# A change to a kernel

A Trainium2 kernel in Tile. Each change is traced through the code before it is run; then its result is given, and at the end why.

## The inputs

From the reference program:

~~~python
D_MODEL = 1024
BATCH = 1
SEQ = 2048
DEPTH = 1
CONV_CH = 512
CONV_WIDTH = 31
N_HEADS = 8
N_KV_HEADS = 2
HEAD_DIM = 64
WINDOW = 128
ATTN_BLOCK = 128
N_GROUPS = 4
EXPERTS_PER_GROUP = 8
N_EXPERTS = N_GROUPS * EXPERTS_PER_GROUP
EXPERT_TOP_K = 2
D_FF_EXPERT = 512
MOE_BLOCK = 128
NORM_EPS = 1e-6
Q_DIM = N_HEADS * HEAD_DIM
KV_DIM = N_KV_HEADS * HEAD_DIM
IN_COLS = 2 * CONV_CH + Q_DIM + 2 * KV_DIM + 2 * D_MODEL
kernel_name = "hybrid_conv_swa_sink_alibi_hiermoe"
_drawn_inputs = setup_inputs
def setup_inputs(seed: int = 0) -> dict:
    key = jax.random.key(seed)
    ks = jax.random.split(key, 24)
    f32 = jnp.float32
    def nrm(k, shape, scale):
        return jax.random.normal(k, shape, f32) * scale
    L = DEPTH
    return {
        "x": jax.random.normal(ks[0], (BATCH, SEQ, D_MODEL), f32),
        "g_mix": 1.0 + nrm(ks[1], (L, D_MODEL), 0.02),
        "w_in": nrm(ks[2], (L, D_MODEL, IN_COLS), D_MODEL ** -0.5),
        "w_dw": nrm(ks[3], (L, CONV_WIDTH, 1, CONV_CH), CONV_WIDTH ** -0.5),
        "b_dw": nrm(ks[4], (L, CONV_CH), 0.02),
        "ln_conv_g": 1.0 + nrm(ks[5], (L, CONV_CH), 0.02),
        "ln_conv_b": nrm(ks[6], (L, CONV_CH), 0.02),
        "sinks": nrm(ks[7], (L, N_HEADS), 0.5),
        "w_conv_out": nrm(ks[8], (L, CONV_CH, D_MODEL), CONV_CH ** -0.5),
        "w_attn_out": nrm(ks[9], (L, Q_DIM, D_MODEL), Q_DIM ** -0.5),
        "w_out": nrm(ks[10], (L, D_MODEL, D_MODEL), D_MODEL ** -0.5),
        "g_ffn": 1.0 + nrm(ks[11], (L, D_MODEL), 0.02),
        "w_group": nrm(ks[12], (L, D_MODEL, N_GROUPS), D_MODEL ** -0.5),
        "b_group": nrm(ks[13], (L, N_GROUPS), 0.01),
        "w_expert": nrm(ks[14], (L, D_MODEL, N_EXPERTS), D_MODEL ** -0.5),
        "b_expert": nrm(ks[15], (L, N_EXPERTS), 0.01),
        "w_gate": nrm(ks[16], (L, N_EXPERTS, D_MODEL, D_FF_EXPERT), D_MODEL ** -0.5),
        "w_up": nrm(ks[17], (L, N_EXPERTS, D_MODEL, D_FF_EXPERT), D_MODEL ** -0.5),
        "w_down": nrm(ks[18], (L, N_EXPERTS, D_FF_EXPERT, D_MODEL), D_FF_EXPERT ** -0.5),
        "g_final": 1.0 + nrm(ks[19], (D_MODEL,), 0.02),
    }
def setup_inputs(seed=0):
    import zlib
    import numpy as np
    out = dict(_drawn_inputs(seed))
    spreads = {}
    factors = {'g_mix': 3.146,
     'ln_conv_g': 10.199,
     'ln_conv_b': 11.262,
     'sinks': 37.742,
     'b_group': 24.378,
     'b_expert': 18.337,
     'g_final': 8.059,
     'b_dw': 6.489,
     'g_ffn': 4.526}
    for name, (base, spread) in spreads.items():
        noise = np.random.default_rng([zlib.crc32(name.encode()), seed]).standard_normal(out[name].shape)
        drawn = base * np.exp(spread * noise) if base else spread * noise
        out[name] = __import__('jax').numpy.asarray(drawn.astype(out[name].dtype))
    for name, factor in factors.items():
        out[name] = (out[name] * factor).astype(out[name].dtype)
    return out
~~~

## The kernel

This version passes the check below.

~~~python
from contextlib import ExitStack
import concourse.bass as bass
import concourse.tile as tile
from concourse import mybir
from concourse._compat import with_exitstack
from concourse.masks import make_identity
F32 = mybir.dt.float32
F32R = mybir.dt.float32r
BF16 = mybir.dt.bfloat16
I32 = mybir.dt.int32
AF = mybir.ActivationFunctionType
OP = mybir.AluOpType
AX = mybir.AxisListType
ENG = mybir.EngineType
PSUM = bass.MemoryType.PSUM
T, D = 2048, 1024
CC, CW = 512, 31
NH, HD, WIN = 8, 64, 128
NG, EG, NE = 4, 8, 32
FF = 512
EPS = 1e-6
TC = 512
NCH = T // TC
NT = TC // 128
RAW, WBUF, AHEAD = 5, 17, 5
FIXED = 2
NBMAX = T // 128
KD = D // 128
BIG = 1.0e30
def _f(ap):
    return ap.bitcast(F32)
def rsqrt(nc, pool, x, shape, scale, tag):
    V = nc.vector
    v = pool.tile(shape, F32, name=tag + "v")
    V.tensor_scalar(v, x, scale, EPS, op0=OP.mult, op1=OP.add)
    r = pool.tile(shape, F32, name=tag + "r")
    nc.scalar.activation(r, v, AF.Sqrt)
    V.reciprocal(r, r)
    V.tensor_tensor(v, v, r, OP.mult)
    V.tensor_tensor(v, v, r, OP.mult)
    V.tensor_scalar(v, v, -0.5, 1.5, op0=OP.mult, op1=OP.add)
    V.tensor_tensor(r, r, v, OP.mult)
    return r
class Dense:
    def __init__(self, tc, ctx, con, a, d):
        self.tc, self.nc, self.con, self.a, self.d = tc, tc.nc, con, a, d
        ec = ctx.enter_context
        self.xn = ec(tc.tile_pool(name="xn", bufs=1))
        self.gm = ec(tc.tile_pool(name="gm", bufs=24))
        self.raw = ec(tc.tile_pool(name="draw", bufs=3))
        self.whi = ec(tc.tile_pool(name="dwhi", bufs=3))
        self.wlo = ec(tc.tile_pool(name="dwlo", bufs=3))
        self.wk = ec(tc.tile_pool(name="dwk", bufs=1))
        self.sm = ec(tc.tile_pool(name="dsm", bufs=2))
        self.ps = ec(tc.tile_pool(name="dps", bufs=1, space=PSUM))
        wk = self.wk
        self.hist = wk.tile([128, 4, CW - 1], F32, name="hist")
        self.nc.vector.memset(self.hist, 0.0)
        self.khi, self.klo, self.vhi, self.vlo = [
            wk.tile([128, 128 + TC], F32R, name=n) for n in ("khi", "klo", "vhi", "vlo")]
        self.xhi, self.xlo = [self.xn.tile([128, KD, TC], F32R, name=n) for n in ("xhi", "xlo")]
        self.qhi, self.qlo = [wk.tile([128, 4, TC], F32R, name=n) for n in ("qhi", "qlo")]
    def unit(self, dt=F32):
        return self.gm.tile([128, CW - 1 + TC], dt, name="gm")
    def scratch(self):
        return self.wk.tile([128, TC], F32, name="sg", bufs=3)
    def mm(self):
        return self.ps.tile([128, 512], F32, name="mm", bufs=4)
    def tp(self):
        return self.ps.tile([128, 512], F32, name="tp", bufs=2)
    def split(self, hi, lo, src):
        self.nc.scalar.copy(hi, src)
        self.nc.vector.tensor_sub(lo, src, _f(hi))
    def weights(self, parts):
        raw = self.raw.tile([128, 1024], F32, name="raw")
        for dst, src in parts:
            self.nc.sync.dma_start(dst(raw), src)
        hi = self.whi.tile([128, 1024], F32R, name="whi")
        lo = self.wlo.tile([128, 1024], F32R, name="wlo")
        self.split(hi, lo, raw)
        return hi, lo
    def wcols(self, w, c0):
        src = w.rearrange("(k p) c -> p k c", p=128)[:, :, c0:c0 + 128]
        return self.weights([(lambda r: r.rearrange("p (k c) -> p k c", c=128), src)])
    def prod3(self, out, ws, xs):
        n = len(ws)
        for k in range(n):
            (wh, wl), (xh, xl) = ws[k], xs[k]
            for i, (w, x) in enumerate(((wh, xh), (wh, xl), (wl, xh))):
                self.nc.tensor.matmul(out, w, x, start=k == 0 and i == 0, stop=k == n - 1 and i == 2)
    def rstd(self, ss, n, cnt):
        return rsqrt(self.nc, self.sm, ss, [128, n], 1.0 / cnt, "rs")
    def norm_in(self, c):
        nc, con = self.nc, self.con
        for i in range(NT):
            x = self.wk.tile([128, D], F32, name="x", bufs=2)
            nc.sync.dma_start(x, self.a.x[c * TC + i * 128:c * TC + (i + 1) * 128, :])
            sq = self.scratch().bitcast(BF16)
            ss = self.sm.tile([128, 1], F32, name="ss")
            nc.scalar.activation(sq, x, AF.Square, accum_out=ss)
            rs = self.rstd(ss, 1, D)
            nc.vector.scalar_tensor_tensor(x, x, rs, con.gmix, op0=OP.mult, op1=OP.mult)
            for s in range(2):
                p = self.tp()
                for k in range(4):
                    nc.tensor.transpose(p[:, k * 128:(k + 1) * 128], x[:, (4 * s + k) * 128:(4 * s + k + 1) * 128],
                                        con.ident)
                dst = (slice(None), slice(4 * s, 4 * s + 4), slice(i * 128, (i + 1) * 128))
                self.split(self.xhi[dst], self.xlo[dst], p.rearrange("p (k t) -> p k t", t=128))
        self.xT = [(self.xhi[:, k, :], self.xlo[:, k, :]) for k in range(KD)]
    def proj(self, c0=None, w=None):
        if w is None:
            w = self.wcols(self.a.w_in, c0)
        hi, lo = w
        p = self.mm()
        self.prod3(p, [(hi[:, k * 128:(k + 1) * 128], lo[:, k * 128:(k + 1) * 128]) for k in range(KD)], self.xT)
        return p
    def conv_in(self, c, t):
        nc = self.nc
        pg = self.proj(CC + t * 128)
        sg = self.scratch()
        nc.scalar.activation(sg, pg, AF.Sigmoid)
        self.behind(self.CONV_STEP)
        pa = self.proj(t * 128)
        v = self.unit()
        nc.gpsimd.tensor_copy(v[:, 0:CW - 1], self.hist[:, t, :])
        nc.vector.tensor_mul(v[:, CW - 1:], pa, sg)
        nc.gpsimd.tensor_copy(self.hist[:, t, :], v[:, TC:])
        self.behind(self.CONV_STEP)
        if t == 0:
            self.acc = []
        self.bg.append(self.conv(t, v))
    CONV_STEP = 5
    def behind(self, n):
        while n and self.bg:
            try:
                next(self.bg[0])
                n -= 1
            except StopIteration:
                self.bg.pop(0)
    def qkv(self, c):
        nc, con = self.nc, self.con
        win = self.a.w_in.rearrange("(k p) c -> p k c", p=128)
        q0 = 2 * CC
        if c:
            for t in (self.khi, self.klo, self.vhi, self.vlo):
                nc.scalar.copy(t[:, 0:128], _f(t[:, TC:]))
        p = self.proj(q0 + 512)
        self.split(self.khi[:, 128:], self.klo[:, 128:], p)
        self.behind(self.CONV_STEP)
        p = self.proj(q0 + 640)
        vc = self.scratch()
        nc.scalar.copy(vc, p)
        pv = self.tp()
        for i in range(NT):
            nc.tensor.transpose(pv[:, i * 128:(i + 1) * 128], vc[:, i * 128:(i + 1) * 128], con.ident)
        self.split(self.vhi[:, 128:], self.vlo[:, 128:], pv)
        self.behind(self.CONV_STEP)
        for j in range(4):
            parts = []
            for s in range(2):
                cs = q0 + (j + 4 * s) * HD
                parts.append((lambda r, s=s: r.rearrange("p (k c) -> p k c", c=128)[:, :, s * HD:(s + 1) * HD],
                              win[:, :, cs:cs + HD]))
            p = self.proj(w=self.weights(parts))
            nc.scalar.activation(self.qhi[:, j, :], p, AF.Copy, scale=HD ** -0.5)
            nc.vector.scalar_tensor_tensor(self.qlo[:, j, :], p, HD ** -0.5, _f(self.qhi[:, j, :]),
                                           op0=OP.mult, op1=OP.subtract)
            self.behind(self.CONV_STEP)
    def conv(self, t, v):
        nc, con = self.nc, self.con
        a = self.unit()[:, :TC]
        self.acc.append(a)
        nc.vector.tensor_scalar(a, v[:, 0:TC], con.cw[:, t, 0:1], con.cw[:, t, CW:CW + 1], op0=OP.mult, op1=OP.add)
        yield
        for j in range(1, CW):
            nc.vector.scalar_tensor_tensor(a, v[:, j:j + TC], con.cw[:, t, j:j + 1], a, op0=OP.mult, op1=OP.add)
            yield
    def conv_norm(self, c):
        nc, con = self.nc, self.con
        pm = self.mm()
        for t in range(4):
            nc.tensor.matmul(pm, con.mean, self.acc[t], start=t == 0, stop=t == 3)
        for t in range(4):
            nc.vector.tensor_sub(self.acc[t], self.acc[t], pm)
        pv = self.mm()
        for t in range(4):
            sq = self.scratch()
            nc.scalar.activation(sq, self.acc[t], AF.Square)
            nc.tensor.matmul(pv, con.mean, sq, start=t == 0, stop=t == 3)
        rs, t2 = self.scratch(), self.scratch()
        nc.scalar.activation(rs, pv, AF.Sqrt, bias=con.eps)
        nc.vector.reciprocal(rs, rs)
        nc.scalar.activation(t2, rs, AF.Square)
        nc.vector.scalar_tensor_tensor(t2, pv, EPS, t2, op0=OP.add, op1=OP.mult)
        nc.vector.tensor_scalar(t2, t2, -0.5, 1.5, op0=OP.mult, op1=OP.add)
        nc.vector.tensor_mul(rs, rs, t2)
        self.y = []
        for t in range(4):
            a = self.acc[t]
            nc.vector.tensor_mul(a, a, rs)
            nc.scalar.activation(a, a, AF.Silu, bias=con.cw[:, t, CW + 2:CW + 3], scale=con.cw[:, t, CW + 1:CW + 2])
            hi, lo = self.unit(F32R)[:, :TC], self.unit(F32R)[:, :TC]
            self.split(hi, lo, a)
            self.y.append((hi, lo))
    def gate(self, j):
        g = []
        for s in range(2):
            p = self.proj(2 * CC + 768 + s * D + j * 128)
            t = self.unit()[:, :TC]
            self.nc.scalar.activation(t, p, AF.Sigmoid)
            g.append(t)
            self.behind(self.CONV_STEP)
        self.gates.append(g)
    def attend(self, c, n, kv):
        nc, con, wk, sm = self.nc, self.con, self.wk, self.sm
        first = c == 0 and n == 0
        k0 = 128 if first else 0
        ps_ = slice(64 * kv, 64 * kv + 64)
        qs = slice(n * 128, n * 128 + 128)
        ks = slice(n * 128 + k0, n * 128 + 256)
        S = wk.tile([128, 4, 256], F32, name="h", bufs=NT)
        sink = con.sinks[:, kv * 4:kv * 4 + 4]
        m = sm.tile([128, 4], F32, name="m")
        for pair in range(2):
            p = self.ps.tile([128, 2, 256], F32, name="sc", bufs=2)
            for hh in range(2):
                j = pair * 2 + hh
                ops = ((self.qhi, self.khi), (self.qhi, self.klo), (self.qlo, self.khi))
                for i, (q, k) in enumerate(ops):
                    nc.tensor.matmul(p[:, hh, k0:], q[ps_, j, qs], k[ps_, ks], start=i == 0, stop=i == 2)
            for hh in range(2):
                j = pair * 2 + hh
                nc.vector.tensor_tensor_reduce(S[:, j, k0:], p[:, hh, k0:], con.bias[:, kv * 4 + j, k0:], 1.0,
                                               sink[:, j:j + 1], OP.add, OP.max, m[:, j:j + 1])
        nm = sm.tile([128, 4], F32, name="nm")
        nc.vector.tensor_scalar(nm, m, -1.0, None, op0=OP.mult)
        den = sm.tile([128, 4], F32, name="den")
        for j in range(4):
            nc.scalar.activation(S[:, j, k0:], S[:, j, k0:], AF.Exp, bias=nm[:, j:j + 1], accum_out=den[:, j:j + 1])
        es = sm.tile([128, 4], F32, name="es")
        nc.vector.tensor_tensor(es, sink, nm, OP.add)
        nc.scalar.activation(es, es, AF.Exp)
        nc.vector.tensor_tensor(den, den, es, OP.add)
        rd = sm.tile([128, 4], F32, name="rd")
        nc.vector.reciprocal(rd, den)
        for j in range(4):
            nc.vector.tensor_scalar(S[:, j, k0:], S[:, j, k0:], rd[:, j:j + 1], None, op0=OP.mult)
        PT = {}
        for kb in range(1 if first else 0, 2):
            p = self.tp()
            for j in range(4):
                nc.tensor.transpose(p[:, j * 128:(j + 1) * 128], S[:, j, kb * 128:(kb + 1) * 128], con.ident)
            hi = wk.tile([128, 512], F32R, name="phi", bufs=2)
            lo = wk.tile([128, 512], F32R, name="plo", bufs=2)
            self.split(hi, lo, p)
            PT[kb] = (hi, lo)
        o = self.mm()
        kbs = sorted(PT)
        self.prod3(o, [(self.vhi[:, (n + kb) * 128:(n + kb + 1) * 128], self.vlo[:, (n + kb) * 128:(n + kb + 1) * 128])
                       for kb in kbs], [PT[kb] for kb in kbs])
        src = o[ps_, :].rearrange("p (j q) -> p j q", q=128)
        self.split(self.qhi[ps_, :, qs], self.qlo[ps_, :, qs], src)
    def merge_attn(self, c):
        nc = self.nc
        wao = self.a.w_attn_out.rearrange("(s j p) c -> s p j c", s=2, p=HD)
        for j in range(0, KD, 2):
            cs = slice(j * 128, (j + 2) * 128)
            r3 = lambda r: r.rearrange("p (k c) -> p k c", c=256)
            hi, lo = self.weights([(lambda r: r3(r)[0:64], wao[0, :, :, cs]), (lambda r: r3(r)[64:128], wao[1, :, :, cs])])
            for s in range(2):
                p = self.mm()
                self.prod3(p, self.wtiles(hi, lo, s), [(self.qhi[:, k, :], self.qlo[:, k, :]) for k in range(4)])
                ga = self.gates[j + s][1]
                nc.vector.tensor_mul(ga, ga, p)
    @staticmethod
    def wtiles(hi, lo, s):
        return [(hi[:, k * 256 + s * 128:k * 256 + (s + 1) * 128], lo[:, k * 256 + s * 128:k * 256 + (s + 1) * 128])
                for k in range(4)]
    def merge_conv(self, c):
        nc = self.nc
        wco = self.a.w_conv_out.rearrange("(k p) c -> p k c", p=128)
        self.mg = []
        for j in range(0, KD, 2):
            cs = slice(j * 128, (j + 2) * 128)
            hi, lo = self.weights([(lambda r: r.rearrange("p (k c) -> p k c", c=256), wco[:, :, cs])])
            for s in range(2):
                p = self.mm()
                self.prod3(p, self.wtiles(hi, lo, s), self.y)
                gc, ga = self.gates[j + s]
                nc.vector.tensor_mul(p, gc, p)
                nc.vector.tensor_add(p, ga, p)
                mh, ml = self.unit(F32R)[:, :TC], self.unit(F32R)[:, :TC]
                self.split(mh, ml, p)
                self.mg.append((mh, ml))
    def out_proj(self, c):
        nc, con, wk = self.nc, self.con, self.wk
        hs = []
        for i in range(NT):
            h = wk.tile([128, D], F32, name="h", bufs=NT)
            nc.sync.dma_start(h, self.a.x[c * TC + i * 128:c * TC + (i + 1) * 128, :])
            hs.append(h)
        wo = self.a.w_out.rearrange("(k p) c -> p k c", p=128)
        for q in range(4):
            cs = slice(q * 256, (q + 1) * 256)
            ws = []
            for s in range(2):
                hi, lo = self.weights([(lambda r: r.rearrange("p (k c) -> p k c", c=256), wo[:, 4 * s:4 * s + 4, cs])])
                ws += [(hi[:, k * 256:(k + 1) * 256], lo[:, k * 256:(k + 1) * 256]) for k in range(4)]
            for i in range(NT):
                p = self.mm()
                ts = slice(i * 128, (i + 1) * 128)
                self.prod3(p[:, :256], [(mh[:, ts], ml[:, ts]) for mh, ml in self.mg], ws)
                nc.vector.tensor_add(hs[i][:, cs], hs[i][:, cs], p[:, :256])
        ss = self.sm.tile([128, NT], F32, name="ss")
        for i in range(NT):
            rows = slice(c * TC + i * 128, c * TC + (i + 1) * 128)
            nc.sync.dma_start(self.d.h[rows, :], hs[i])
            sq = self.scratch().bitcast(BF16)
            nc.scalar.activation(sq, hs[i], AF.Square, accum_out=ss[:, i:i + 1])
        rs = self.rstd(ss, NT, D)
        for i in range(NT):
            rows = slice(c * TC + i * 128, c * TC + (i + 1) * 128)
            nc.vector.scalar_tensor_tensor(hs[i], hs[i], rs[:, i:i + 1], con.gffn, op0=OP.mult, op1=OP.mult)
            nc.sync.dma_start(self.d.xn2[rows, :], hs[i])
        self.hs = hs
    def router(self, c):
        nc, con, wk, sm = self.nc, self.con, self.wk, self.sm
        pl = self.mm()
        for k in range(KD):
            p = self.tp()
            for i in range(NT):
                nc.tensor.transpose(p[:, i * 128:(i + 1) * 128], self.hs[i][:, k * 128:(k + 1) * 128], con.ident)
            hi = wk.tile([128, 512], F32R, name="phi", bufs=2)
            lo = wk.tile([128, 512], F32R, name="plo", bufs=2)
            self.split(hi, lo, p)
            nc.tensor.matmul(pl, con.wr[:, k, :], hi, start=k == 0, stop=False)
            nc.tensor.matmul(pl, con.wr[:, k, :], lo, start=False, stop=k == KD - 1)
        lt = self.scratch()
        nc.scalar.copy(lt, pl)
        pt = self.tp()
        for i in range(NT):
            nc.tensor.matmul(pt[:, i * 36:(i + 1) * 36], lt[:, i * 128:(i + 1) * 128], con.sel, start=True, stop=True)
        L = sm.tile([128, NT, 36], F32, name="L", bufs=1)
        ptv = pt[:, 0:NT * 36].rearrange("p (i e) -> p i e", e=36)
        nc.vector.tensor_tensor(L, ptv, con.br.unsqueeze(1).to_broadcast([128, NT, 36]), OP.add)
        self.route(c, L)
    def route(self, c, L):
        nc, con, sm = self.nc, self.con, self.sm
        V = nc.vector
        def t(name, *s, dt=F32):
            return sm.tile([128, NT] + list(s), dt, name=name, bufs=1)
        def bc(ap, n):
            return ap.unsqueeze(2).to_broadcast([128, NT, n])
        def io(ap, n):
            return ap[:, 0:n].unsqueeze(1).to_broadcast([128, NT, n])
        def argmax(x, n, tag):
            mx = t(tag + "m")
            V.tensor_reduce(mx, x, AX.X, OP.max)
            eq = t(tag + "q", n)
            V.tensor_tensor(eq, x, bc(mx, n), OP.is_equal)
            V.tensor_tensor(eq, eq, io(con.iom, n), OP.mult)
            ix = t(tag + "i")
            V.tensor_reduce(ix, eq, AX.X, OP.min)
            oh = t(tag + "o", n)
            V.tensor_tensor(oh, io(con.iom, n), bc(ix, n), OP.is_equal)
            return mx, ix, oh
        gl = L[:, :, 0:NG]
        gmx, gix, goh = argmax(gl, NG, "g")
        gs = t("gs", NG)
        V.tensor_tensor(gs, gl, bc(gmx, NG), OP.subtract)
        nc.scalar.activation(gs, gs, AF.Exp)
        pg = t("pg")
        V.tensor_reduce(pg, gs, AX.X, OP.add)
        V.reciprocal(pg, pg)
        em = t("em", NG, EG)
        el = L[:, :, NG:].rearrange("p i (g e) -> p i g e", e=EG)
        for i in range(NT):
            V.tensor_tensor(em[:, i], el[:, i], goh[:, i, :].unsqueeze(2).to_broadcast([128, NG, EG]), OP.mult)
        ei = t("ei", EG)
        V.tensor_reduce(ei, em.rearrange("p i g e -> p i e g"), AX.X, OP.add)
        m1, i1, o1 = argmax(ei, EG, "a")
        e2 = t("e2", EG)
        V.scalar_tensor_tensor(e2, o1, -BIG, ei, op0=OP.mult, op1=OP.add)
        m2, i2, _ = argmax(e2, EG, "b")
        ex = t("ex")
        V.tensor_tensor(ex, m2, m1, OP.subtract)
        nc.scalar.activation(ex, ex, AF.Exp)
        r = t("r")
        V.tensor_scalar(r, ex, 1.0, None, op0=OP.add)
        V.reciprocal(r, r)
        V.tensor_tensor(r, r, pg, OP.mult)
        ent = t("ent", 2, 2, dt=I32)
        w = _f(ent)
        V.tensor_copy(w[:, :, 0, 1], r)
        V.tensor_tensor(w[:, :, 1, 1], r, ex, OP.mult)
        nc.gpsimd.iota(ent[:, :, :, 0], pattern=[[128, NT], [0, 2]], base=c * TC, channel_multiplier=1)
        eid = t("eid", 2)
        gb = t("gb")
        V.tensor_scalar(gb, gix, float(EG), float(32 * EG + 32), op0=OP.mult, op1=OP.add)
        V.tensor_tensor(eid[:, :, 0], gb, i1, OP.add)
        V.tensor_tensor(eid[:, :, 1], gb, i2, OP.add)
        oh = t("oh", 2, NE)
        for k in range(2):
            V.tensor_tensor(oh[:, :, k, :], con.io32k.unsqueeze(1).to_broadcast([128, NT, NE]), bc(eid[:, :, k], NE),
                            OP.is_equal)
        A = t("A", NE, dt=BF16)
        V.tensor_tensor(A, oh[:, :, 0, :], oh[:, :, 1, :], OP.add)
        pp = self.tp()
        for i in range(NT):
            o = pp[:, i * NE:(i + 1) * NE]
            nc.tensor.matmul(o, con.tri, A[:, i, :], start=True, stop=i == 0)
            for i2_ in range(i):
                nc.tensor.matmul(o, con.one, A[:, i2_, :], start=False, stop=i2_ == i - 1)
        o = pp[:, NT * NE:(NT + 1) * NE]
        for i in range(NT):
            nc.tensor.matmul(o, con.one, A[:, i, :], start=i == 0, stop=i == NT - 1)
        pos = t("pos", NE)
        V.tensor_tensor(pos, pp[:, 0:NT * NE].rearrange("p (i e) -> p i e", e=NE),
                        con.run.unsqueeze(1).to_broadcast([128, NT, NE]), OP.add)
        V.tensor_tensor(con.run, con.run, o, OP.add)
        for k in range(2):
            V.tensor_tensor(oh[:, :, k, :], oh[:, :, k, :], pos, OP.mult)
        sp = t("sp", 2)
        V.tensor_reduce(sp, oh, AX.X, OP.add)
        si = t("si", 2, dt=I32)
        V.tensor_copy(si, sp)
        V.tensor_scalar(si, si, 7, None, op0=OP.arith_shift_right)
        sh = t("sh", 2)
        V.tensor_copy(sh, si)
        rw = t("rw", 2)
        V.tensor_scalar(rw, eid, float(NBMAX), None, op0=OP.mult)
        V.scalar_tensor_tensor(rw, sp, float(NE * NBMAX), rw, op0=OP.mult, op1=OP.add)
        V.scalar_tensor_tensor(rw, sh, float(1 - 128 * NE * NBMAX), rw, op0=OP.mult, op1=OP.add)
        ri = t("ri", 2, dt=I32)
        V.tensor_copy(ri, rw)
        for i in range(NT):
            for k in range(2):
                st = nc.gpsimd.indirect_dma_start(
                    out=self.d.slots, out_offset=bass.IndirectOffsetOnAxis(ap=ri[:, i, k:k + 1], axis=0),
                    in_=ent[:, i, k, :], in_offset=None)
                for o in self.d.scat:
                    self.tc.declare_no_dep(st.ins, o.ins, reason="rows of another assignment")
                self.d.scat.append(st)
    def run(self):
        self.bg = []
        self.norm_in(0)
        for c in range(NCH):
            self.gates = []
            for t in range(0 if c == 0 else 2, 4):
                self.conv_in(c, t)
            self.qkv(c)
            for i in range(8):
                self.gate(i)
                if i == 6:
                    self.behind(1000)
                    self.conv_norm(c)
                self.attend(c, i // 2, i % 2)
            self.merge_attn(c)
            self.merge_conv(c)
            if c + 1 < NCH:
                self.norm_in(c + 1)
            self.out_proj(c)
            if c + 1 < NCH:
                for t in range(2):
                    self.conv_in(c + 1, t)
            self.router(c)
class Moe:
    def __init__(self, tc, ctx, con, a, d):
        self.tc, self.nc, self.con, self.a, self.d = tc, tc.nc, con, a, d
        self.order = dict((i, i) for i in range(FIXED))
        ec = ctx.enter_context
        self.raw = ec(tc.tile_pool(name="raw", bufs=RAW, reuse_waits="tile"))
        self.w = ec(tc.tile_pool(name="w", bufs=WBUF, reuse_waits="tile"))
        wk = self.wk = ec(tc.tile_pool(name="mwk", bufs=1, reuse_waits="tile"))
        self.ps = ec(tc.tile_pool(name="mps", bufs=1, space=PSUM))
        self.W, self.sl, self.code = {}, {}, {}
    def setup(self):
        wk = self.wk
        self.h = wk.tile([128, FF], F32, name="h")
        self.pidx = wk.tile([128, 1], I32, name="pidx")
        self.xb = [wk.tile([128, D], F32, name=f"xb{i}") for i in range(2)]
        self.xe = [wk.tile([128, D], F32, name=f"xe{i}") for i in range(2)]
        for t in self.xb + self.xe:
            self.nc.gpsimd.memset(t, 0.0)
    def split(self, hi, lo, src):
        self.nc.scalar.copy(hi, src)
        self.nc.vector.tensor_sub(lo, src, _f(hi))
    def of(self, ap, i):
        e = self.order[i]
        return ap[e] if isinstance(e, int) else ap[bass.ds(e, 1)].rearrange("o r c -> (o r) c")
    def fetch(self, i, cs):
        out = []
        for c in cs if i < NE else ():
            r = self.raw.tile([128, 1024], F32, name="r")
            if c < KD:
                src = self.of((self.a.w_gate, self.a.w_up)[c % 2], i).rearrange("(k p) c -> p k c", p=128)
                self.nc.sync.dma_start(r.rearrange("p (k c) -> p k c", c=FF), src[:, c // 2 * 2:c // 2 * 2 + 2, :])
            else:
                src = self.of(self.a.w_down, i)
                self.nc.sync.dma_start(r, src[(c - KD) * 128:(c - KD + 1) * 128, :])
            w = self.w.tile([128, 2, 1024], F32R, name="w")
            self.W.setdefault(i, {})[c] = (w[:, 0, :], w[:, 1, :])
            out.append((w, r))
        return out
    def halve(self, ws):
        for w, r in ws:
            self.split(w[:, 0, :], w[:, 1, :], r)
    def load(self, i, cs):
        self.halve(self.fetch(i, cs))
    def load_slots(self, i):
        if i >= NE:
            return
        t = self.wk.tile([128, NBMAX, 2], I32, name="sl", bufs=4)
        sv = self.d.slots.rearrange("(p c) w -> p c w", p=128)
        self.code[i] = v = self.nc.values_load(self.row[0:1, i:i + 1], min_val=0, max_val=NE * NBMAX + NE - 1)
        if i not in self.order:
            self.order[i] = v % NE
        e = self.order[i]
        self.nc.sync.dma_start(t, sv[:, e * NBMAX:(e + 1) * NBMAX, :] if isinstance(e, int)
                               else sv[:, bass.ds(e * NBMAX, NBMAX), :])
        self.sl[i] = t
    def col(self, i, b):
        return self.sl[i][:, b, 0:1], _f(self.sl[i][:, b, 1:2])
    def gather(self, idx, xg):
        self.nc.gpsimd.indirect_dma_start(
            out=xg, out_offset=None, in_=self.d.xn2, in_offset=bass.IndirectOffsetOnAxis(ap=idx, axis=0),
            bounds_check=T - 1, oob_is_err=False)
    def px(self, base):
        return self.ps.tile([128, 512], F32, name="pxb" if base else "pxe", bufs=2)
    def pend_h(self, base):
        nc = self.nc
        ph = self.px(base)
        for f in range(4):
            nc.tensor.transpose(ph[:, f * 128:(f + 1) * 128], self.h[:, f * 128:(f + 1) * 128], self.con.ident)
        hi = self.wk.tile([128, 512], F32R, name="hThi")
        lo = self.wk.tile([128, 512], F32R, name="hTlo")
        self.split(hi, lo, ph)
        return hi, lo
    def down(self, W, hT):
        nc = self.nc
        py = [self.ps.tile([128, 512], F32, name=f"py{s}", bufs=1) for s in range(2)]
        for f in range(4):
            fs = slice(f * 128, (f + 1) * 128)
            whi, wlo = W[KD + f]
            for i, (h, w) in enumerate(((hT[0], whi), (hT[0], wlo), (hT[1], whi))):
                for s in range(2):
                    nc.tensor.matmul(py[s], h[:, fs], w[:, s * 512:(s + 1) * 512], start=f == 0 and i == 0,
                                     stop=f == 3 and i == 2)
        return py
    def scatter(self, py):
        y = self.wk.tile([128, D], F32, name="y", bufs=1)
        for s in range(2):
            self.nc.scalar.copy(y[:, s * 512:(s + 1) * 512], py[s])
        self.nc.gpsimd.indirect_dma_start(
            out=self.d.h, out_offset=bass.IndirectOffsetOnAxis(ap=self.pidx, axis=0), in_=y, in_offset=None,
            compute_op=OP.add)
    def block(self, e, col, xg, pend, rest=(), mid=None, after=None, base=False):
        nc, con = self.nc, self.con
        tag = "b" if base else "e"
        xhi = self.wk.tile([128, D], F32R, name="xh" + tag)
        xlo = self.wk.tile([128, D], F32R, name="xl" + tag)
        def tx(s):
            pt = self.px(base)
            for k in range(4):
                nc.tensor.transpose(pt[:, k * 128:(k + 1) * 128], xg[:, (4 * s + k) * 128:(4 * s + k + 1) * 128],
                                    con.ident)
            ss = slice(s * 512, (s + 1) * 512)
            self.split(xhi[:, ss], xlo[:, ss], pt)
        pg = self.ps.tile([128, FF], F32, name="pg", bufs=1)
        pu = self.ps.tile([128, FF], F32, name="pu", bufs=1)
        def gate_up(k0, k1):
            W = self.W[e]
            for x, part in ((xhi, 0), (xhi, 1), (xlo, 0)):
                for k in range(k0, k1):
                    st, sp = k == 0 and x is xhi and part == 0, k == KD - 1 and x is xlo
                    for p, c in ((pg, 0), (pu, 1)):
                        w = W[k // 2 * 2 + c][part]
                        nc.tensor.matmul(p, x[:, k * 128:(k + 1) * 128], w[:, k % 2 * FF:(k % 2 + 1) * FF],
                                         start=st, stop=sp)
        tx(0)
        tx(1)
        gate_up(0, 2)
        self.load(e, rest[:1])
        hT = self.pend_h(base) if pend is not None else None
        self.load(e, rest[1:KD - AHEAD])
        gate_up(2, 4)
        self.load(e, rest[KD - AHEAD:])
        if mid:
            mid()
        py = self.down(pend, hT) if pend is not None else None
        if after:
            after()
        if pend is not None:
            self.scatter(py)
        gate_up(4, KD)
        sg = self.wk.tile([128, FF], F32, name="sgm")
        nc.scalar.activation(sg, pg, AF.Silu)
        nc.vector.scalar_tensor_tensor(self.h, sg, col[1], pu, op0=OP.mult, op1=OP.mult)
        nc.gpsimd.tensor_copy(self.pidx, col[0])
    def run(self):
        tc, nc = self.tc, self.nc
        self.load_slots(0)
        self.load_slots(1)
        self.gather(self.col(0, 0)[0], self.xb[0])
        for e in range(NE):
            v = self.code[e]
            more = v > NE + NE - 1
            for case in tc.Switch({ENG.Pool: more}, 2):
                if case == 1:
                    self.gather(self.col(e, 1)[0], self.xe[1])
            if e + 1 < NE:
                self.gather(self.col(e + 1, 0)[0], self.xb[(e + 1) % 2])
            nxt = []
            def after():
                nxt.extend(self.fetch(e + 1, range(AHEAD)))
                for case in tc.Switch({ENG.Activation: more, ENG.DVE: more}, 2):
                    if case == 0:
                        self.halve(nxt)
            self.block(e, self.col(e, 0), self.xb[e % 2], self.W.get(e - 1), range(AHEAD, 12),
                       lambda: self.load_slots(e + 2), after, True)
            self.W.pop(e - 1, None)
            self.extra(e, 1, v, nxt)
        self.scatter(self.down(self.W[NE - 1], self.pend_h(True)))
    def extra(self, e, b, v, nxt):
        tc = self.tc
        with tc.If(v > b * NE + NE - 1):
            if b < 4:
                self.gather(self.col(e, b + 1)[0], self.xe[(b + 1) % 2])
                self.block(e, self.col(e, b), self.xe[b % 2], self.W[e], mid=lambda: self.halve(nxt))
                self.extra(e, b + 1, v, ())
            else:
                with tc.For_i(4, v // NE) as i:
                    cc = self.wk.tile([128, 2], I32, name="cc")
                    self.nc.gpsimd.tensor_copy(cc, self.sl[e][:, bass.ds(i, 1), :].rearrange("p a b -> p (a b)"))
                    self.gather(cc[:, 0:1], self.xe[0])
                    self.block(e, (cc[:, 0:1], _f(cc[:, 1:2])), self.xe[0], self.W[e])
def expert_order(tc, pool, con, pt):
    nc = tc.nc
    V = nc.vector
    big = float(NE)
    kr = pool.tile([128, NE], F32, name="kr")
    V.scalar_tensor_tensor(kr, con.run, big, con.io32k, op0=OP.mult, op1=OP.add)
    V.tensor_tensor(kr, kr, con.late, OP.mult)
    nc.tensor.transpose(pt[0:NE, 0:NE], kr[0:NE, :], con.ident[0:NE, 0:NE])
    kc = pool.tile([NE, NE], F32, name="kc")
    V.tensor_copy(kc, pt[0:NE, 0:NE])
    gt = pool.tile([NE, NE], F32, name="gt")
    rk = pool.tile([NE, 4], F32, name="rk")
    V.tensor_tensor(gt, kr[0:NE, :], kc, OP.is_gt)
    V.tensor_reduce(rk[:, 0:1], gt, AX.X, OP.add)
    last = float(NE - FIXED - 1)
    V.tensor_scalar(rk[:, 1:2], rk[:, 0:1], 2.0, float(FIXED), op0=OP.mult, op1=OP.add)
    V.tensor_scalar(rk[:, 2:3], rk[:, 0:1], -2.0, 2.0 * last + 1.0 + FIXED, op0=OP.mult, op1=OP.add)
    V.tensor_tensor(rk[:, 1:2], rk[:, 1:2], rk[:, 2:3], OP.min)
    V.tensor_tensor(rk[:, 1:2], rk[:, 1:2], con.pid[0:NE, 0:1], OP.subtract)
    V.tensor_tensor(rk[:, 1:2], rk[:, 1:2], con.pid[0:NE, 1:2], OP.mult)
    V.tensor_tensor(rk[:, 1:2], rk[:, 1:2], con.pid[0:NE, 0:1], OP.add)
    q = pool.tile([NE, NE], F32, name="q")
    V.tensor_scalar(q, con.io32k[0:NE, :], rk[:, 1:2], None, op0=OP.is_equal)
    nbi = pool.tile([128, NE], I32, name="nbi")
    nbf = pool.tile([128, NE], F32, name="nbf")
    V.tensor_scalar(nbf, con.run, 127.0, None, op0=OP.add)
    V.tensor_copy(nbi, nbf)
    V.tensor_scalar(nbi, nbi, 7, None, op0=OP.arith_shift_right)
    V.tensor_copy(nbf, nbi)
    nc.tensor.transpose(pt[0:NE, NE:2 * NE], nbf[0:NE, :], con.ident[0:NE, 0:NE])
    nbc = pool.tile([NE, 1], F32, name="nbc")
    V.tensor_copy(nbc, pt[0:NE, NE:NE + 1])
    V.scalar_tensor_tensor(nbc, nbc, big, con.pid[0:NE, 0:1], op0=OP.mult, op1=OP.add)
    nc.tensor.matmul(pt[0:1, 64:64 + NE], nbc, q, start=True, stop=True)
    row = pool.tile([1, NE], I32, name="row")
    V.tensor_copy(row, pt[0:1, 64:96])
    return row
class NS:
    pass
def constants(tc, ctx, a):
    nc = tc.nc
    con = NS()
    p = ctx.enter_context(tc.tile_pool(name="con", bufs=1))
    con.pool = p
    con.ident = p.tile([128, 128], F32, name="ident")
    make_identity(nc, con.ident)
    con.eps = p.tile([128, 1], F32, name="eps")
    nc.vector.memset(con.eps, EPS)
    con.io32k = p.tile([128, NE], F32, name="io32k")
    nc.gpsimd.iota(con.io32k, pattern=[[1, NE]], base=0, channel_multiplier=0, allow_small_or_imprecise_dtypes=True)
    con.late = p.tile([128, NE], F32, name="late")
    nc.vector.memset(con.late, 1.0)
    nc.vector.memset(con.late[:, 0:FIXED], -1.0)
    con.pid = p.tile([128, 2], F32, name="pid")
    nc.gpsimd.iota(con.pid[:, 0:1], pattern=[[0, 1]], base=0, channel_multiplier=1, allow_small_or_imprecise_dtypes=True)
    nc.vector.tensor_scalar(con.pid[:, 1:2], con.pid[:, 0:1], float(FIXED), None, op0=OP.is_ge)
    con.run = p.tile([128, NE], F32, name="run")
    nc.vector.memset(con.run, 0.0)
    return con
def dense_constants(tc, ctx, con, a, dn):
    nc = tc.nc
    p = ctx.enter_context(tc.tile_pool(name="dcon", bufs=1))
    con.mean = p.tile([128, 128], F32, name="mean")
    nc.vector.memset(con.mean, 1.0 / CC)
    con.one = p.tile([128, 128], BF16, name="one")
    nc.vector.memset(con.one, 1.0)
    con.tri = p.tile([128, 128], BF16, name="tri")
    nc.gpsimd.affine_select(con.tri, con.one, [[1, 128]], OP.is_gt, 0.0, base=0, channel_multiplier=-1)
    con.bias = p.tile([128, NH, 2 * WIN], BF16, name="bias")
    con.iom = p.tile([128, EG], F32, name="iom")
    nc.gpsimd.iota(con.iom, pattern=[[1, EG]], base=-32, channel_multiplier=0, allow_small_or_imprecise_dtypes=True)
    con.sel = p.tile([128, 36], F32, name="sel")
    nc.vector.tensor_copy(con.sel, con.ident[:, 0:36])
    nc.vector.tensor_add(con.sel, con.sel, con.ident[:, 36:72])
    con.gffn = p.tile([128, D], F32, name="gffn")
    nc.scalar.dma_start(con.gffn, a.g_ffn.to_broadcast([128, D]))
    con.sinks = p.tile([128, NH], F32, name="sinks")
    nc.scalar.dma_start(con.sinks, a.sinks.to_broadcast([128, NH]))
    con.br = p.tile([128, 36], F32, name="br")
    nc.scalar.dma_start(con.br[:, 0:NG], a.b_group.to_broadcast([128, NG]))
    nc.scalar.dma_start(con.br[:, NG:], a.b_expert.to_broadcast([128, NE]))
    con.cw = p.tile([128, 4, CW + 3], F32, name="cw")
    con.gmix = p.tile([128, D], F32, name="gmix")
    nc.scalar.dma_start(con.gmix, a.g_mix.to_broadcast([128, D]))
    con.wr = p.tile([128, KD, 128], F32R, name="wr")
    rel = dn.scratch()[:, 0:2 * WIN]
    nc.gpsimd.iota(rel, pattern=[[-1, 2 * WIN]], base=WIN, channel_multiplier=1, allow_small_or_imprecise_dtypes=True)
    nc.gpsimd.affine_select(rel, rel, [[-1, 2 * WIN]], OP.is_ge, BIG, base=WIN, channel_multiplier=1)
    nc.gpsimd.affine_select(rel, rel, [[1, 2 * WIN]], OP.is_gt, BIG, base=0, channel_multiplier=-1)
    for h in range(NH):
        nc.vector.tensor_scalar(con.bias[:, h, :], rel, -2.0 ** (-8.0 * (h + 1) / NH), None, op0=OP.mult)
    rows = dn.scratch()[0:CW + 3, :]
    nc.scalar.dma_start(rows[0:CW, :], a.w_dw)
    nc.scalar.dma_start(rows[CW:CW + 1, :], a.b_dw)
    nc.scalar.dma_start(rows[CW + 1:CW + 2, :], a.ln_conv_g)
    nc.scalar.dma_start(rows[CW + 2:CW + 3, :], a.ln_conv_b)
    for t in range(4):
        pc = dn.tp()[:, 0:CW + 3]
        nc.tensor.transpose(pc, rows[:, t * 128:(t + 1) * 128], con.ident[0:CW + 3, 0:CW + 3])
        nc.vector.tensor_copy(con.cw[:, t, :], pc)
    wr = dn.scratch()[:, 0:KD * 36].rearrange("p (k c) -> p k c", c=36)
    nc.scalar.dma_start(wr[:, :, 0:NG], a.w_group.rearrange("(k p) c -> p k c", p=128))
    nc.scalar.dma_start(wr[:, :, NG:], a.w_expert.rearrange("(k p) c -> p k c", p=128))
    z = dn.scratch()[:, 0:KD * 56].rearrange("p (k c) -> p k c", c=56)
    nc.vector.memset(z, 0.0)
    nc.vector.tensor_copy(con.wr[:, :, 72:128], z)
    nc.vector.tensor_copy(con.wr[:, :, 0:36], wr)
    nc.vector.tensor_sub(con.wr[:, :, 36:72], wr, _f(con.wr[:, :, 0:36]))
@with_exitstack
def block_kernel(ctx, tc, x, g_mix, w_in, w_dw, b_dw, ln_conv_g, ln_conv_b, sinks, w_conv_out, w_attn_out, w_out,
                 g_ffn, w_group, b_group, w_expert, b_expert, w_gate, w_up, w_down, g_final, out, dbg=None):
    nc = tc.nc
    a = NS()
    a.x, a.g_mix, a.w_in, a.w_dw = x[0], g_mix, w_in[0], w_dw.rearrange("o w i c -> (o w i) c")
    a.b_dw, a.ln_conv_g, a.ln_conv_b, a.sinks = b_dw, ln_conv_g, ln_conv_b, sinks
    a.w_conv_out, a.w_attn_out, a.w_out = w_conv_out[0], w_attn_out[0], w_out[0]
    a.g_ffn, a.w_group, a.b_group, a.w_expert, a.b_expert = g_ffn, w_group[0], b_group, w_expert[0], b_expert
    a.w_gate, a.w_up, a.w_down = w_gate[0], w_up[0], w_down[0]
    d = NS()
    d.h = nc.dram_tensor("h_scratch", [T + 128, D], F32, kind="Internal").ap()
    d.xn2 = nc.dram_tensor("xn2_scratch", [T, D], F32, kind="Internal").ap()
    d.slots = nc.dram_tensor("slot_scratch", [128 * NE * NBMAX, 2], I32, kind="Internal").ap()
    d.scat = []
    con = constants(tc, ctx, a)
    sv = d.slots.rearrange("(p c) w -> p c w", p=128)
    with tc.tile_pool(name="init", bufs=1) as ip:
        e = ip.tile([128, NE * NBMAX, 2], I32, name="empty")
        nc.vector.memset(e, 0)
        nc.gpsimd.iota(e[:, :, 0], pattern=[[0, NE * NBMAX]], base=T, channel_multiplier=1)
        nc.scalar.dma_start(sv, e)
        z = ip.tile([128, D], F32, name="zero")
        nc.vector.memset(z, 0.0)
        nc.scalar.dma_start(d.h[T:T + 128, :], z)
    with ExitStack() as dctx:
        dn = Dense(tc, dctx, con, a, d)
        dense_constants(tc, dctx, con, a, dn)
        dn.run()
    with ExitStack() as mctx:
        mo = mctx.enter_context(tc.tile_pool(name="ord", bufs=1))
        m = Moe(tc, mctx, con, a, d)
        m.load(0, range(5))
        m.setup()
        m.row = expert_order(tc, mo, con, m.ps.tile([128, 512], F32, name="pxe", bufs=2))
        with tc.manual_schedule(engines={ENG.PE, ENG.Activation, ENG.DVE, ENG.Pool}):
            m.run()
    fp = ctx.enter_context(tc.tile_pool(name="fin", bufs=4))
    fc = ctx.enter_context(tc.tile_pool(name="finc", bufs=1))
    gf = fc.tile([128, D], F32, name="gf")
    nc.scalar.dma_start(gf, g_final.unsqueeze(0).to_broadcast([128, D]))
    for i in range(T // 128):
        rows = slice(i * 128, (i + 1) * 128)
        t = fp.tile([128, D], F32, name="ft")
        nc.sync.dma_start(t, d.h[rows, :])
        sq = fp.tile([128, D], F32, name="fsq", bufs=2)
        ss = fp.tile([128, 1], F32, name="fss")
        nc.scalar.activation(sq, t, AF.Square, accum_out=ss)
        rs = rsqrt(nc, fp, ss, [128, 1], 1.0 / D, "f")
        nc.vector.scalar_tensor_tensor(t, t, rs, gf, op0=OP.mult, op1=OP.mult)
        nc.sync.dma_start(out[0, rows, :], t)
_INS = ['x', 'g_mix', 'w_in', 'w_dw', 'b_dw', 'ln_conv_g', 'ln_conv_b', 'sinks', 'w_conv_out', 'w_attn_out', 'w_out',
        'g_ffn', 'w_group', 'b_group', 'w_expert', 'b_expert', 'w_gate', 'w_up', 'w_down', 'g_final']
_OUTS = [((1, 2048, 1024), 'float32')]
def kernel(**inputs):
    import numpy as _np
    import concourse.bacc as _bacc
    import concourse.tile as _tile
    from concourse import mybir as _mybir
    from concourse.bass_utils import run_bass_kernel_spmd as _run
    nc = _bacc.Bacc("TRN2", target_bir_lowering=False, num_devices=1)
    arrays, args = {}, []
    for name in _INS:
        arr = _np.ascontiguousarray(inputs[name])
        arrays[f"in_{name}_dram"] = arr
        args.append(nc.dram_tensor(f"in_{name}_dram", arr.shape, _mybir.dt.from_np(arr.dtype), kind="ExternalInput").ap())
    for i, (shape, dtype) in enumerate(_OUTS):
        dt = _mybir.dt.from_np(_np.dtype(dtype))
        args.append(nc.dram_tensor(f"out_{i}_dram", shape, dt, kind="ExternalOutput").ap())
    with _tile.TileContext(nc) as tc:
        block_kernel(tc, *args)
    r = _run(nc, [arrays], core_ids=[0])
    return r.results[0]["out_0_dram"]
~~~

## The check

Each version is built for the chip and then run in the instruction-level simulator with its race detector on. The run must end, and the outputs must be finite and agree with the reference within bounds. A version can fail by a data race, a semaphore race, a deadlock, NaN or inf, wrong values, a read of memory that it has not written, or a refusal by the build. The simulator fills memory that was never written with NaN and refuses most reads of bytes that still belong to an earlier tile. Tile gives a tile its slot at its first write; tiles of one tag take their slots in the order in which the code first writes them, while other ready work may be reordered; a deadlock over slots is found when the kernel is built.

## Change 1, to the kernel above

~~~diff
--- before.py
+++ after.py
@@ -22,7 +22,7 @@
 TC = 512
 NCH = T // TC
 NT = TC // 128
-RAW, WBUF, AHEAD = 5, 17, 5
+RAW, WBUF, AHEAD = 6, 18, 6
 FIXED = 2
 NBMAX = T // 128
 KD = D // 128
@@ -479,9 +479,9 @@
         wk = self.wk
         self.h = wk.tile([128, FF], F32, name="h")
         self.pidx = wk.tile([128, 1], I32, name="pidx")
-        self.xb = [wk.tile([128, D], F32, name=f"xb{i}") for i in range(2)]
-        self.xe = [wk.tile([128, D], F32, name=f"xe{i}") for i in range(2)]
-        for t in self.xb + self.xe:
+        self.xb = wk.tile([128, D], F32, name="xb")
+        self.xe = wk.tile([128, D], F32, name="xe")
+        for t in (self.xb, self.xe):
             self.nc.gpsimd.memset(t, 0.0)
     def split(self, hi, lo, src):
         self.nc.scalar.copy(hi, src)
@@ -581,9 +581,9 @@
         tx(0)
         tx(1)
         gate_up(0, 2)
-        self.load(e, rest[:1])
+        self.load(e, rest[:2])
         hT = self.pend_h(base) if pend is not None else None
-        self.load(e, rest[1:KD - AHEAD])
+        self.load(e, rest[2:KD - AHEAD])
         gate_up(2, 4)
         self.load(e, rest[KD - AHEAD:])
         if mid:
@@ -602,23 +602,25 @@
         tc, nc = self.tc, self.nc
         self.load_slots(0)
         self.load_slots(1)
-        self.gather(self.col(0, 0)[0], self.xb[0])
+        self.gather(self.col(0, 0)[0], self.xb)
         for e in range(NE):
             v = self.code[e]
             more = v > NE + NE - 1
             for case in tc.Switch({ENG.Pool: more}, 2):
                 if case == 1:
-                    self.gather(self.col(e, 1)[0], self.xe[1])
-            if e + 1 < NE:
-                self.gather(self.col(e + 1, 0)[0], self.xb[(e + 1) % 2])
+                    self.gather(self.col(e, 1)[0], self.xe)
             nxt = []
+            def early():
+                self.load_slots(e + 2)
+                if e + 1 < NE:
+                    self.gather(self.col(e + 1, 0)[0], self.xb)
             def after():
                 nxt.extend(self.fetch(e + 1, range(AHEAD)))
                 for case in tc.Switch({ENG.Activation: more, ENG.DVE: more}, 2):
                     if case == 0:
                         self.halve(nxt)
-            self.block(e, self.col(e, 0), self.xb[e % 2], self.W.get(e - 1), range(AHEAD, 12),
-                       lambda: self.load_slots(e + 2), after, True)
+            self.block(e, self.col(e, 0), self.xb, self.W.get(e - 1), range(AHEAD, 12),
+                       early, after, True)
             self.W.pop(e - 1, None)
             self.extra(e, 1, v, nxt)
         self.scatter(self.down(self.W[NE - 1], self.pend_h(True)))
@@ -626,15 +628,17 @@
         tc = self.tc
         with tc.If(v > b * NE + NE - 1):
             if b < 4:
-                self.gather(self.col(e, b + 1)[0], self.xe[(b + 1) % 2])
-                self.block(e, self.col(e, b), self.xe[b % 2], self.W[e], mid=lambda: self.halve(nxt))
+                def mid():
+                    self.gather(self.col(e, b + 1)[0], self.xe)
+                    self.halve(nxt)
+                self.block(e, self.col(e, b), self.xe, self.W[e], mid=mid)
                 self.extra(e, b + 1, v, ())
             else:
                 with tc.For_i(4, v // NE) as i:
                     cc = self.wk.tile([128, 2], I32, name="cc")
                     self.nc.gpsimd.tensor_copy(cc, self.sl[e][:, bass.ds(i, 1), :].rearrange("p a b -> p (a b)"))
-                    self.gather(cc[:, 0:1], self.xe[0])
-                    self.block(e, (cc[:, 0:1], _f(cc[:, 1:2])), self.xe[0], self.W[e])
+                    self.gather(cc[:, 0:1], self.xe)
+                    self.block(e, (cc[:, 0:1], _f(cc[:, 1:2])), self.xe, self.W[e])
 def expert_order(tc, pool, con, pt):
     nc = tc.nc
     V = nc.vector
@@ -775,7 +779,7 @@
     with ExitStack() as mctx:
         mo = mctx.enter_context(tc.tile_pool(name="ord", bufs=1))
         m = Moe(tc, mctx, con, a, d)
-        m.load(0, range(5))
+        m.load(0, range(AHEAD))
         m.setup()
         m.row = expert_order(tc, mo, con, m.ps.tile([128, 512], F32, name="pxe", bufs=2))
         with tc.manual_schedule(engines={ENG.PE, ENG.Activation, ENG.DVE, ENG.Pool}):
~~~

### Trace

**Step 1. The diff in order.**
- Constants: `RAW, WBUF, AHEAD = 6, 18, 6`. This touches pool `raw` (4096 B tiles), pool `w` (8192 B tiles) and every range built on `AHEAD`.
- `setup`: the two-tile lists `xb` and `xe` become one tile each, `[128, D]` F32.
- `block`: slices `rest[:2]` and `rest[2:KD - AHEAD]`.
- `run`: the gather for expert e+1 moves from before the block into `early`, passed as `mid`. The Switch gather targets the single `xe`.
- `extra`: the gather for b+1 moves into `mid`, and the For_i body uses the single `xe`.
- `block_kernel`: `m.load(0, range(AHEAD))`.

**Step 2. Does SBUF still hold everything?** Bytes per partition, small tiles padded to 32:
- `raw` 6×4096 = 24576, and `w` 18×8192 = 147456.
- `mwk`: h 2048, pidx 32, xb and xe 8192, sl 4×128 = 512, xhb/xlb/xhe/xle 16384, hThi/hTlo 4096, sgm 2048, y 4096, cc 32. Together 37440.
- `con`: ident 512, eps 32, io32k 128, late 128, pid 32, run 128. Together 960.
- `ord`: kr, kc, gt, q, nbi, nbf, row 7×128 = 896, rk 32, nbc 32. Together 960.

The total is 211392 B. The Trainium skill's SBUF page gives about 208 KiB usable. That leaves about 1,400 B. The dense and init pools are closed by then, and `fin` opens after `mctx` ends. The sum fits, narrowly; any small hidden constants of the builder are not printed.

**Step 3. Does every weight chunk get loaded once, before its use?** `rest = range(6, 12)` and `KD - AHEAD` = 2. So `rest[:2]` is 6, 7, `rest[2:2]` is empty, and `rest[2:]` is 8 to 11. `fetch` of an empty range returns `[]`, and `halve([])` does nothing.

`gate_up(0, 2)` reads chunks 0 and 1, `gate_up(2, 4)` reads 2 and 3, and `gate_up(4, KD)` reads 4 to 7. Chunks 0 to 5 come from the earlier `after`, or from `m.load(0, range(AHEAD))` for expert 0. Chunks 6 and 7 are loaded before `gate_up(4, KD)`. Chunks 8 to 11 are read by a later `down`. All twelve keys of `self.W[e]` exist when looked up.

**Step 4. Does the ring of 18 `w` tiles deadlock or lose live data?** Number the tiles 12e+c.
- Expert 0: 0 to 5 are written before the loop, 6 to 11 in its block, and expert 1's 12 to 17 in `after`. That fills 18 slots exactly with no reuse.
- Middle, e=10: `rest` writes 126 to 131, taking slots of 108 to 113, which are expert 9's chunks 0 to 5. Their last readers are the `gate_up` calls in expert 9's base and extra blocks, all before this block.
- Then `after` writes 132 to 137, taking 114 to 119, expert 9's chunks 6 to 11. Chunks 6 and 7 ended with expert 9's blocks. Chunks 8 to 11 end in `py = self.down(pend, hT)`, which precedes `after()`.
- Extra blocks of expert 10 keep 120 to 131 live beside 132 to 137: 18 again. Their `down` uses `self.W[e]`, not expert 9's tiles, so `halve(nxt)` in `mid` has no slot waiting for something later.
- e=31: `fetch(32, …)` returns an empty list, and `rest` reuses tiles of expert 30 already read.

The Activation and Vector writes wait for PE work that stands earlier in the PE order. No cycle arises.

**Step 5. Is `RAW` = 6 enough for six outstanding raws?** `fetch(e + 1, range(AHEAD))` writes six `r` tiles before any is halved. Their slots belonged to raws 6 to 11 of expert e, halved by the three `load` calls above in the same block. When `more` holds, the six remain until `mid` in the first extra block halves them. No extra block fetches, since its `rest` is empty. The next raw request comes in block e+1, after that halving. In the other case, Switch case 0 halves them. Six slots suffice exactly, also for the initial load.

**Step 6. Can the gather for e+1 overwrite `xb` while block e reads it?** The reads are the `tx(0)` and `tx(1)` transposes, both written before `mid()`. The later stages read `xhi` and `xlo`, not `xg`. Thus the gather in `early` is a write after reads on one tracked tile, and Tile emits the wait of Pool on PE. Block e+1's `tx(0)` is then a read after that write and waits for the gather's completion.

First trip: the gather of column (0,0), transposes, gather of (1,0). Middle trip e=10: transposes of expert 10, then the gather of 11. Last, e=31: `if e + 1 < NE` skips. Extras of expert e between use `xe`, so `xb` keeps expert e+1's rows.

**Step 7. Are the indices ready in `early`?** `self.col(e + 1, 0)` reads `sl[e+1]`, filled by `load_slots` in block e-1, or before the loop for 0 and 1. `load_slots(e + 2)` takes the slot of e-2 out of four, whose users have all passed. The closure over `e` is called within the same trip.

**Step 8. Does one `xe` serve all extra blocks?** The Switch gathers column 1 before the base block. `extra(e, 1, …)` transposes `xe`, then `mid` gathers column 2; `extra(e, 2, …)` reads it, and so on to column 4 after block 3. At b=4 the For_i gathers column i again before each block, so the order is write, read, write, read. Without a second extra block the column 2 indices are all at least T, and `bounds_check=T - 1` skips those rows. The next expert's Switch gather follows the reads of the previous conditional in program order, and the tile is tracked in both. The condition `more` equals that of `extra` at b=1, `v > NE + NE - 1`, so the block never runs without its gather.

**Step 9. Can skipped rows hold NaN?** Both tiles are zeroed by `for t in (self.xb, self.xe)`. Afterwards they hold finite rows of earlier gathers. Padding rows carry weight 0 in `col[1]` and their scatter goes to rows T to T+127. Stale finite rows give zeros there.

**Step 10. Can Pool's new position close a wait cycle?** Pool in block e: Switch gather, xb gather, scatter, `pidx` copy. The xb gather needs `tx(1)`, and PE reaches that needing only the earlier gather and the PSUM evacuations. The scatter needs `py`, which comes from earlier PE, Activation and Vector work. In an extra block, Pool waits on transposes inside the same If, whose `xe` was gathered before it. Nothing upstream waits on the delayed gather. `pidx` is still copied after the scatter that reads it.

**Step 11. Weighing.** The operands keep their shapes, dtypes and engines, and no `xb[...]` list use remains. The riskiest new access is the gather into the only `xb` during block e, closed by `tx(1)` standing before `mid()` with a tracked dependence. The remaining doubt is the roughly 1,400 B of space and how the builder treats the conditional `xe` accesses. The forecast is a pass.

Verdict before the run: it passes the check (chance of passing: 85 in 100).

### Result

The version passed the check.

## Why change 1 passed

A near version deadlocked:

~~~text
DeadlockException: Deadlock detected!
Tile r_11831 (needed by I-11832, InstDMACopy from kernel.py::498) is waiting for a slot of tag 'r' (without tag= or offset=, a tile's tag is its name) of pool 'raw' (bufs=4); all of that tag's slots are held by r_11819, r_11822, r_11825, r_11828.
If the tiles on a line above must be live at the same time, raise bufs= for their tag or give some of them another tag.
  line 819, in kernel: with _tile.TileContext(nc) as tc:
~~~

From that version to this one:

~~~diff
--- before.py
+++ after.py
@@ -23,5 +23,5 @@
 NCH = T // TC
 NT = TC // 128
-RAW, WBUF, AHEAD = 4, 18, 6
+RAW, WBUF, AHEAD = 6, 18, 6
 FIXED = 2
 NBMAX = T // 128
~~~

A place without slack is the raw ring. `after` runs `nxt.extend(self.fetch(e + 1, range(AHEAD)))`, which writes six `r` tiles in a row. Their readers, `self.halve(nxt)`, come only later: in Switch case 0, or in `mid` of the first extra block. So six raws are live together, and `RAW, WBUF, AHEAD = 6, 18, 6` gives exactly six slots.

The near version differs only in `RAW`, which was 4. Its message shows four holders, `r_11819`, `r_11822`, `r_11825` and `r_11828`, and a fifth tile, `r_11831`, waiting with its `InstDMACopy`. The even spacing of three ids fits one `fetch` running with no split between the tiles. The fetch is likely the one in `after`; the message does not say whether it is that or `m.load(0, range(AHEAD))`. The four slots return only after the halving; where that sits in a Switch, scheduled as one unit, the unit also reads the fifth and sixth tiles, so neither side can go first.

The deciding rule is that a tile holds its slot from first write until its last reader; the message states the slot shortage and the code gives the count. The first kernel was protected by `RAW` = `AHEAD` = 5.

On a chip. No chip run of this version is shown, and a pass in the simulator leaves that open.

The trace in hindsight. The forecast was right. Step 5 decided it: it counts six outstanding raws against six slots and names both places that halve them; the near version's message confirms that four slots of `raw` are too few. Step 4's ring also recounts: 12 live tiles plus 6 prefetched are 18, and tiles 132 to 137 take the slots of 114 to 119. Step 2's sum recounts to 211392 B, about 1,400 B below the limit of about 208 KiB. The pass settles the two doubts left open in step 11, the narrow space and the conditional accesses to the single `xe`. Step 2 left the builder's hidden constants open as not printed; the build fitted.

To carry over. When a change raises the prefetch depth of a fetch whose readers come only after the whole batch, or inside a conditional unit, count the staging tiles live at once and compare that with the staging pool's `bufs`, apart from the ring of final tiles.
